# A change to a kernel

A Trainium2 kernel in Tile. Each change is traced through the code before it is run; then its result is given, and at the end why.

## The inputs

From the reference program:

~~~python
D_MODEL = 1024
BATCH = 1
SEQ = 256
DEPTH = 1
N_MIXERS = 4
NORM_EPS = 1e-6
NEG_INF = -1e30
F32 = jnp.float32
MOBA_HEADS = 16
MOBA_HEAD_DIM = D_MODEL // MOBA_HEADS
MOBA_BLOCK = 256
MOBA_TOPK = 3
MOBA_Q_CHUNK = 16
RWKV_HEAD_DIM = 64
RWKV_HEADS = D_MODEL // RWKV_HEAD_DIM
RWKV_DECAY_LORA = 64
RWKV_AAA_LORA = 64
RWKV_GATE_LORA = 160
RWKV_GN_EPS = 64e-5
RWKV_N_MIX = 6
SSD_D_INNER = 2 * D_MODEL
SSD_HEAD_DIM = 64
SSD_HEADS = SSD_D_INNER // SSD_HEAD_DIM
SSD_GROUPS = 4
SSD_STATE = 128
SSD_CONV = 4
SSD_CHUNK = 128
SSD_CONV_DIM = SSD_D_INNER + 2 * SSD_GROUPS * SSD_STATE
SSD_IN_DIM = SSD_D_INNER + SSD_CONV_DIM + SSD_HEADS
SSD_NORM_EPS = 1e-5
CONF_KERNEL = 31
CONF_LN_EPS = 1e-5
D_FF = 2816
FFN_CONV = 3
HEAD_DIM = 64
N_SB_HEADS = 8
N_FOX_HEADS = 8
SB_WIDTH = N_SB_HEADS * HEAD_DIM
FOX_WIDTH = N_FOX_HEADS * HEAD_DIM
MIX_WIDTH = SB_WIDTH + FOX_WIDTH
IN_WIDTH = 3 * SB_WIDTH + 3 * FOX_WIDTH + N_FOX_HEADS
BLOCK_Q = 128
N_MOD = 9
EPS = 1e-6
def setup_inputs(seed=0):
    out = dict(first_inputs(seed))
    for name, value in second_inputs(seed + 1).items():
        if name != "x":
            out[name + "_2"] = value
    return out
def setup_inputs(seed=0):
    import zlib
    import numpy as np
    out = dict(_drawn_inputs(seed))
    spreads = {}
    factors = {'norm_mix': 6.647,
     'norm_ffn': 3.605,
     'ffn_conv_b': 6.878,
     'b_mod_2': 3.667,
     'g_ffn1_2': 6.365,
     'g_mix_2': 4.587,
     'g_q_2': 8.0,
     'g_k_2': 8.0,
     'g_ffn2_2': 7.975}
    for name, (base, spread) in spreads.items():
        noise = np.random.default_rng([zlib.crc32(name.encode()), seed]).standard_normal(out[name].shape)
        drawn = base * np.exp(spread * noise) if base else spread * noise
        out[name] = jnp.asarray(drawn.astype(out[name].dtype))
    for name, factor in factors.items():
        out[name] = (out[name] * factor).astype(out[name].dtype)
    return out
~~~

## The kernel

This version passes the check below.

~~~python
from contextlib import ExitStack
import numpy as np
import concourse.bass as bass
import concourse.tile as tile
from concourse import mybir
from concourse.masks import make_identity
from concourse._compat import with_exitstack
F32 = mybir.dt.float32
F32R = mybir.dt.float32r
AF = mybir.ActivationFunctionType
ALU = mybir.AluOpType
AX = mybir.AxisListType
P = 128
T = 256
D = 1024
KT = D // P
NJ = 2816 // P
NPAIR = 8
PC = 1024
EPS = 1e-6
BIG = float(2.0**100)
def _stream():
    s = []
    for w in ("a", "b"):
        for p in range(NPAIR):
            s += [(w, "q", p), (w, "k", p)]
            if p == 2:
                s += [(w, "v", i) for i in range(4)]
            if p == V1_AFTER[w]:
                s += [(w, "v", i) for i in range(4, 8)]
        s += [(w, "o", p) for p in range(NPAIR)]
        for f in ("0", "1") if w == "a" else ("2",):
            for j in range(NJ):
                s += [(f, "g", j), (f, "u", j)]
                if j >= LAG:
                    s.append((f, "d", j - LAG))
            s += [(f, "d", j) for j in range(NJ - LAG, NJ)]
    return s
LAG = 3
V1_AFTER = {"a": 5, "b": 2}
PIECES = _stream()
NPIECES = len(PIECES)
PER_LOAD = 2
LOAD_AHEAD = 6
SPLIT_AHEAD = 4
SPLIT_DELAY = 100
SB_FOX = [0, 4, 1, 5, 2, 6, 3, 7]
VEC = {}
_off = 0
for _n, _w in (("nm", 8), ("nf", 8), ("nfin", 8), ("g1", 8), ("gm", 8), ("g2", 8), ("bmod", 72),
               ("gq", 4), ("gk", 4), ("cw0", 44), ("cw1", 44), ("cw2", 44), ("cb", 44), ("bf", 1)):
    VEC[_n] = (_off, _w)
    _off += _w
NVEC = _off
@with_exitstack
def block_kernel(ctx: ExitStack, tc: tile.TileContext, xT, vec, crep, wstream, wf, wmod, out):
    nc = tc.nc
    act, dve, pool, pe = nc.scalar, nc.vector, nc.gpsimd, nc.tensor
    const = ctx.enter_context(tc.tile_pool(name="const", bufs=1))
    work = ctx.enter_context(tc.tile_pool(name="work", bufs=2))
    wpool = ctx.enter_context(tc.tile_pool(name="wpool", bufs=3))
    psum = ctx.enter_context(tc.tile_pool(name="psum", bufs=2, space=bass.MemoryType.PSUM))
    uid = [0]
    def nm(s):
        uid[0] += 1
        return f"{s}_{uid[0]}"
    def ctile(shape, name, dt=F32):
        return const.tile(shape, dt, tag=name, name=name)
    def small(tag, shape, bufs=2):
        return work.tile(shape, F32, tag=tag, name=nm(tag), bufs=bufs)
    def dense_bank():
        return psum.tile([P, 512], F32, tag="dense", name=nm("dense"), bufs=2)
    def side_bank():
        return psum.tile([P, 512], F32, tag="side", name=nm("side"), bufs=2)
    def acc_bank(i):
        return psum.tile([P, 512], F32, tag=f"acc{i}", name=nm("acc"), bufs=1)
    def wt(n=512):
        return work.tile([P, 512], F32, tag="w", name=nm("w"), bufs=7)[:, 0:n]
    def pt(n=384):
        return work.tile([P, 384], F32R, tag="pt", name=nm("pt"), bufs=8)[:, 0:n]
    def f32(ap):
        return ap.bitcast(F32)
    def mm(o, lhsT, rhs, start=False, stop=False):
        tc.keep_in_program_order(pe.matmul(o, lhsT, rhs, start=start, stop=stop, skip_group_check=True))
    def mm3(o, sh, sl, mh, ml, start=False, stop=False):
        mm(o, sh, mh, start=start)
        mm(o, sh, ml)
        mm(o, sl, mh, stop=stop)
    def transpose(o, i):
        n = i.shape[0]
        tc.keep_in_program_order(pe.transpose(o, i, ident[0:n, 0:n]))
    side = []
    def later(n, fn):
        side.append([n, fn])
    def step(n):
        for t in side:
            t[0] -= n
        while True:
            due = [t for t in side if t[0] <= 0]
            if not due:
                return
            side.remove(due[0])
            due[0][1]()
    def hurry():
        step(max(1, min(t[0] for t in side)))
    vecs = ctile([P, NVEC], "vecs")
    nc.sync.dma_start(vecs, vec)
    x = ctile([P, KT, T], "x")
    nc.sync.dma_start(x[:, 0:4], xT[:, 0:4])
    def vcol(name, i=0, n=1):
        o = VEC[name][0] + i
        return vecs[:, o : o + n]
    index_of = {pc: i for i, pc in enumerate(PIECES)}
    raw, hi, lo = {}, {}, {}
    state = {"loaded": 0, "split": 0}
    def load_to(i):
        while state["loaded"] <= min(i, NPIECES - 1):
            n = state["loaded"]
            k = min(PER_LOAD, NPIECES - n)
            t = wpool.tile([P, PER_LOAD * PC], F32, tag="w32", name=nm("w32"), bufs=4)
            nc.sync.dma_start(t[:, : k * PC], wstream[:, n * PC : (n + k) * PC])
            for i_ in range(k):
                raw[PIECES[n + i_]] = t[:, i_ * PC : (i_ + 1) * PC]
            state["loaded"] += k
    def split_to(i):
        while state["split"] <= min(i, NPIECES - 1):
            pc = PIECES[state["split"]]
            load_to(state["split"])
            pr = tc.cur_priority
            tc.cur_priority = pr + SPLIT_DELAY
            h = wpool.tile([P, PC], F32R, tag="wh", name=nm("wh"), bufs=6)
            l = wpool.tile([P, PC], F32R, tag="wl", name=nm("wl"), bufs=6)
            act.copy(h, raw[pc])
            dve.tensor_tensor(out=l, in0=raw[pc], in1=f32(h), op=ALU.subtract)
            tc.cur_priority = pr
            hi[pc], lo[pc] = h, l
            state["split"] += 1
    def weights(pc):
        i = index_of[pc]
        load_to(i + LOAD_AHEAD)
        split_to(i + SPLIT_AHEAD)
        return hi[pc], lo[pc]
    load_to(1)
    nc.sync.dma_start(x[:, 4:8], xT[:, 4:8])
    load_to(3)
    wfs = ctile([P, KT, 8], "wfs")
    act.dma_start(wfs, wf)
    def big(tag, dt):
        return const.tile([P, 1536], dt, tag=tag, name=nm(tag), bufs=1)
    vh, vl = [None, None], [None, None]
    def v_alloc():
        for i in range(2):
            for lst, tag in ((vh, "va" if i == 0 else "vb"), (vl, "vc" if i == 0 else "vd")):
                lst[i] = big(tag, F32R).rearrange("p (t a f) -> p t a f", t=2, a=4)
                pool.memset(f32(lst[i][:, :, :, 64:128]), 0.0)
    ident = ctile([P, P], "ident")
    make_identity(nc, ident)
    identr = ctile([P, P], "identr", F32R)
    dve.tensor_copy(identr, ident)
    ones = ctile([P, P], "ones")
    pool.memset(ones, 1.0)
    mhalf = ctile([P, 8], "mhalf")
    pool.memset(mhalf, -0.5)
    cmask = ctile([P, T], "cmask")
    pool.memset(cmask, 0.0)
    pool.affine_select(out=cmask[:, P:T], in_=cmask[:, P:T], compare_op=ALU.is_ge,
                       fill=BIG, base=0, pattern=[[-1, P]], channel_multiplier=1)
    tmp = wt(P)
    pool.memset(tmp, 0.0)
    pool.affine_select(out=tmp, in_=tmp, compare_op=ALU.is_gt,
                       fill=-BIG, base=0, pattern=[[1, P]], channel_multiplier=-1)
    smask = ctile([P, P], "smask", F32R)
    dve.tensor_copy(smask, tmp)
    tmp2 = wt(T)
    pool.memset(tmp2, -1.0)
    pool.affine_select(out=tmp2[:, 0:P], in_=tmp2[:, 0:P], compare_op=ALU.is_ge,
                       fill=0.0, base=0, pattern=[[-1, P]], channel_multiplier=1)
    ntri = ctile([P, T], "ntri", F32R)
    dve.tensor_copy(ntri, tmp2)
    ctri = ctile([P, P], "ctri")
    pool.memset(ctri, 1.0)
    pool.affine_select(out=ctri, in_=ctri, compare_op=ALU.is_ge,
                       fill=0.0, base=0, pattern=[[1, P]], channel_multiplier=-1)
    hsel = ctile([P, 2], "hsel")
    pool.memset(hsel, 1.0)
    pool.affine_select(out=hsel[:, 0:1], in_=hsel[:, 0:1], compare_op=ALU.is_ge,
                       fill=0.0, base=63, pattern=[[0, 1]], channel_multiplier=-1)
    pool.affine_select(out=hsel[:, 1:2], in_=hsel[:, 1:2], compare_op=ALU.is_ge,
                       fill=0.0, base=-64, pattern=[[0, 1]], channel_multiplier=1)
    tmp3 = wt(8)
    pool.memset(tmp3, 0.0)
    for b in (0, -32):
        pool.affine_select(out=tmp3, in_=tmp3, compare_op=ALU.not_equal, fill=1.0, base=b,
                           pattern=[[-1, 8]], channel_multiplier=1)
    fsel = ctile([P, 8], "fsel", F32R)
    dve.tensor_copy(fsel, tmp3)
    ftr = ctile([P, T], "ftr", F32R)
    pool.memset(f32(ftr), 0.0)
    lf40 = ctile([P, 2, 40], "lf40")
    pool.memset(lf40, 0.0)
    gf2 = ctile([P, KT, 2], "gf2")
    pool.memset(gf2[:, :, 0], 1.0)
    pool.tensor_tensor(out=gf2[:, :, 1], in0=vcol("nfin", 0, 8), in1=vcol("nfin", 0, 8), op=ALU.mult)
    hh = ctile([P, KT, T + 2], "hh", F32R)
    hl = ctile([P, KT, T + 2], "hl", F32R)
    osto = ctile([P, 2, NPAIR, T], "osto", F32R)
    modacc = ctile([P, 72], "modacc")
    mod = ctile([P, 72], "mod")
    cst = {}
    mstate = {"loaded": 0, "done": 0}
    def mod_start(limit):
        mstate["limit"] = limit
        cst["c"] = big("vd", F32)[:, 0:D]
        act.dma_start(cst["c"], crep)
        act.activation(cst["c"], cst["c"], AF.Silu)
    def mod_load(to):
        while mstate["loaded"] < min(to, mstate["limit"]):
            i = mstate["loaded"]
            raw[("m", i)] = big(("va", "vb", "vc")[i % 3], F32)[:, 0:D]
            nc.sync.dma_start(raw[("m", i)], wmod[:, i])
            mstate["loaded"] += 1
    def mod_steps(j, j0, j1, total):
        if not j0 <= j <= j1:
            return
        n = j1 - j0 + 1
        for _ in range((j - j0 + 1) * total // n - (j - j0) * total // n):
            i = mstate["done"]
            mod_load(i + 3)
            tc.keep_in_program_order(
                dve.scalar_tensor_tensor(out=raw[("m", i)], in0=raw[("m", i)], scalar=1.0, in1=cst["c"],
                                         op0=ALU.mult, op1=ALU.mult, accum_out=modacc[:, i : i + 1]))
            mstate["done"] += 1
    def mod_vectors(s, gname):
        o = 24 * s
        dve.tensor_tensor(out=mod[:, o : o + 16], in0=modacc[:, o : o + 16],
                          in1=vcol("bmod", o, 16), op=ALU.add)
        a = ctile([P, 8], f"ga{s}")
        dve.scalar_tensor_tensor(out=a, in0=mod[:, o + 8 : o + 16], scalar=1.0, in1=vcol(gname, 0, 8),
                                 op0=ALU.add, op1=ALU.mult)
        return a, mod[:, o : o + 8]
    def mod_gate(s, f):
        o = 24 * s + 16
        dve.tensor_tensor(out=mod[:, o : o + 8], in0=modacc[:, o : o + 8],
                          in1=vcol("bmod", o, 8), op=ALU.add)
        g = ctile([P, 8], f"gate{s}")
        dve.tensor_scalar(g, mod[:, o : o + 8], 1.0, f, op0=ALU.add, op1=ALU.mult)
        return g
    def rstd(s):
        u = small("nu", [P, 2])
        dve.tensor_scalar(u, s, 1.0 / D, EPS, op0=ALU.mult, op1=ALU.add)
        r = small("nr", [P, 2])
        pool.tensor_tensor(out=r, in0=u, in1=mhalf[:, 0:2], op=ALU.pow)
        return r
    def spread_start(rs):
        dg = wt(T).rearrange("p (i q) -> p i q", i=2)
        for i in range(2):
            dve.tensor_scalar(dg[:, i], ones, rs[:, i : i + 1], None, op0=ALU.mult)
        return dg
    def spread_end(dg):
        r = side_bank()
        for i in range(2):
            transpose(r[:, i * P : (i + 1) * P], dg[:, i])
        row = small("row", [P, T])
        act.copy(row, r[:, 0:T])
        return row
    def raw_tile(k, g):
        act.activation(hh[:, k, 0:T], x[:, k], AF.Copy, scale=g[:, k : k + 1])
        dve.scalar_tensor_tensor(out=hl[:, k, 0:T], in0=x[:, k], scalar=g[:, k : k + 1],
                                 in1=f32(hh[:, k, 0:T]), op0=ALU.mult, op1=ALU.subtract)
    def apply_norm(row, g, shift):
        for k in range(KT):
            t = wt(T)
            dve.scalar_tensor_tensor(out=t, in0=x[:, k], scalar=g[:, k : k + 1], in1=row,
                                     op0=ALU.mult, op1=ALU.mult)
            if shift is None:
                act.copy(hh[:, k, 0:T], t)
                dve.tensor_tensor(out=hl[:, k, 0:T], in0=t, in1=f32(hh[:, k, 0:T]), op=ALU.subtract)
            else:
                act.activation(hh[:, k, 0:T], t, AF.Identity, bias=shift[:, k : k + 1])
                dve.scalar_tensor_tensor(out=hl[:, k, 0:T], in0=t, scalar=shift[:, k : k + 1],
                                         in1=f32(hh[:, k, 0:T]), op0=ALU.add, op1=ALU.subtract)
    def begin(g, shift, units, final_g=None):
        n = T if shift is None else T + 2
        if shift is not None:
            for i in range(2):
                act.copy(hh[:, :, T + i], shift)
                dve.tensor_tensor(out=hl[:, :, T + i], in0=shift, in1=f32(hh[:, :, T + i]), op=ALU.subtract)
        sb = side_bank()
        rows_, sq = [], []
        if final_g is None:
            total = wt(T)
            act.activation(total, x[:, 0], AF.Square)
            for k in range(1, KT):
                q = wt(T)
                act.activation(q, x[:, k], AF.Square)
                pool.tensor_tensor(out=total, in0=total, in1=q, op=ALU.add)
        def tiny(k):
            q = wt(T)
            act.activation(q, x[:, k], AF.Square)
            sq.append(q)
        def sums():
            if final_g is None:
                for i in range(2):
                    mm(sb[:, i : i + 1], total[:, i * P : (i + 1) * P], ones[:, 0:1], start=(i == 0), stop=True)
                dg = spread_start(rstd(sb[:, 0:2]))
                later(7, lambda: finish(dg, None))
                return
            s1 = sb[:, 0:4].rearrange("p (i n) -> p i n", i=2)
            r1 = rstd(s1[:, :, 0])
            u2 = small("u2", [P, 2], 1)
            dve.tensor_tensor(out=u2, in0=r1, in1=r1, op=ALU.mult)
            dve.tensor_tensor(out=u2, in0=s1[:, :, 1], in1=u2, op=ALU.mult)
            r2 = rstd(u2)
            r12 = small("r12", [P, 2], 1)
            dve.tensor_tensor(out=r12, in0=r2, in1=r1, op=ALU.mult)
            dg = spread_start(r12)
            later(10, lambda: finish(dg, spread_start(r1)))
        def finish(dg, dg1):
            rows_.append(spread_end(dg))
            if dg1 is not None:
                rows_.append(spread_end(dg1))
        if final_g is None:
            later(18, sums)
        us, banks = [], []
        for i, unit in enumerate(units):
            bs = [acc_bank(2 * i), acc_bank(2 * i + 1)] if i < 2 else [dense_bank(), dense_bank()]
            ws = [weights(pc) for pc in unit]
            for k in range(KT):
                if final_g is not None and i == 0:
                    tiny(k)
                c = slice(k * P, (k + 1) * P)
                for s in range(2):
                    mm3(bs[s][:, 0:n], ws[s][0][:, c], ws[s][1][:, c], hh[:, k, 0:n], hl[:, k, 0:n],
                        start=(k == 0), stop=(k == KT - 1))
                if final_g is not None and i == 0 and k > 0:
                    for kk in (k - 1, k) if k == KT - 1 else (k - 1,):
                        for t in range(2):
                            mm(sb[:, 2 * t : 2 * t + 2], sq[kk][:, t * P : (t + 1) * P], gf2[:, kk],
                               start=(kk == 0 and t == 0), stop=(kk == KT - 1))
                step(2)
            if final_g is not None and i == 0:
                sums()
            banks.append(bs)
        while not rows_:
            hurry()
        apply_norm(rows_[0], g, shift)
        for bs in banks:
            u = wt()
            for s in range(2):
                h = u[:, s * T : (s + 1) * T]
                dve.tensor_tensor(out=h, in0=bs[s][:, 0:T], in1=rows_[0], op=ALU.mult)
                if shift is not None:
                    c = small("wsh", [P, 1])
                    dve.tensor_copy(c, bs[s][:, T : T + 1])
                    act.activation(h, h, AF.Identity, bias=c)
            us.append(u)
        if final_g is not None:
            cst["row"] = rows_[1]
        return us
    def add_to_x(acc, gate, then=None):
        for m in range(KT):
            a = acc[m // 2][:, (m % 2) * T : (m % 2) * T + T]
            if gate is None:
                dve.tensor_tensor(out=x[:, m], in0=a, in1=x[:, m], op=ALU.add)
            else:
                dve.scalar_tensor_tensor(out=x[:, m], in0=a, scalar=gate[:, m : m + 1], in1=x[:, m],
                                         op0=ALU.mult, op1=ALU.add)
            if m % 2:
                then(m - 1)
                then(m)
    def proj_back(acc, pc, ah, al, first, last):
        wh, wl = weights(pc)
        for m in range(KT):
            o = acc[m // 2][:, (m % 2) * T : (m % 2) * T + T]
            c = slice(m * P, (m + 1) * P)
            mm3(o, wh[:, c], wl[:, c], ah, al, start=(first and m % 2 == 0), stop=last)
            step(1)
    def one_tile(b, s, pc):
        wh, wl = weights(pc)
        for k in range(KT):
            c = slice(k * P, (k + 1) * P)
            mm3(b[:, s * T : (s + 1) * T], wh[:, c], wl[:, c], hh[:, k, 0:T], hl[:, k, 0:T],
                start=(k == 0 and s == 0), stop=(k == KT - 1))
            step(1)
    def two_tiles(b, pa, pb):
        one_tile(b, 0, pa)
        one_tile(b, 1, pb)
    def ffn(f, g, shift, per_unit, final_g=None):
        us = begin(g, shift, [((f, "g", j), (f, "u", j)) for j in range(3)], final_g)
        pend = {}
        for j in range(NJ):
            if j < len(us):
                b = us[j]
            else:
                b = dense_bank() if j % 2 else side_bank()
                two_tiles(b, (f, "g", j), (f, "u", j))
            w = wt()
            sg, a = w[:, 0:T], w[:, T : 2 * T]
            ah, al = pt(T), pt(T)
            if f == "0":
                cc = wt().rearrange("p (s t) -> p s t", s=2)
                for s in range(2):
                    act.activation(cc[:, s], b[:, s * T : (s + 1) * T], AF.Identity,
                                   bias=vcol("cb", s * NJ + j), scale=vcol("cw2", s * NJ + j))
                for s in range(2):
                    for tap in (1, 2):
                        dve.scalar_tensor_tensor(
                            out=cc[:, s, tap:], in0=b[:, s * T : (s + 1) * T - tap],
                            scalar=vcol(f"cw{2 - tap}", s * NJ + j), in1=cc[:, s, tap:],
                            op0=ALU.mult, op1=ALU.add)
                act.activation(sg, cc[:, 0], AF.Silu)
                dve.tensor_tensor(out=a, in0=sg, in1=cc[:, 1], op=ALU.mult)
            else:
                act.activation(sg, b[:, 0:T], AF.Silu)
                dve.tensor_tensor(out=a, in0=b[:, T : 2 * T], in1=sg, op=ALU.mult)
            act.copy(ah, a)
            dve.tensor_tensor(out=al, in0=a, in1=f32(ah), op=ALU.subtract)
            per_unit(j)
            pend[j] = (ah, al)
            if j == LAG:
                acc = [acc_bank(i) for i in range(4)]
            if j >= LAG:
                proj_back(acc, (f, "d", j - LAG), *pend.pop(j - LAG), first=(j == LAG), last=False)
        for j in range(NJ - LAG, NJ):
            proj_back(acc, (f, "d", j), *pend.pop(j), first=False, last=(j == NJ - 1))
        return acc
    def v_chunk(w, c):
        bs = [dense_bank(), dense_bank()]
        for i in range(4):
            wh, wl = weights((w, "v", 4 * c + i))
            for t in range(2):
                b = bs[t]
                tk = slice(t * P, (t + 1) * P)
                for k in (2 * i, 2 * i + 1):
                    r = slice((k % 2) * 512, (k % 2) * 512 + 512)
                    mm(b, hh[:, k, tk], wh[:, r], start=(k == 0))
                    mm(b, hh[:, k, tk], wl[:, r])
                    mm(b, hl[:, k, tk], wh[:, r], stop=(k == KT - 1))
                    step(2)
        for t in range(2):
            src = bs[t].rearrange("p (a s f) -> p a s f", a=4, s=2)
            for s in range(2):
                oh = vh[c][:, t, :, s * 128 : s * 128 + 64]
                ol = vl[c][:, t, :, s * 128 : s * 128 + 64]
                act.copy(oh, src[:, :, s])
                dve.tensor_tensor(out=ol, in0=src[:, :, s], in1=f32(oh), op=ALU.subtract)
    def qk_tiles():
        return (work.tile([P, 2, T], F32R, tag="qkh", name=nm("qkh"), bufs=2),
                work.tile([P, 2, T], F32R, tag="qkl", name=nm("qkl"), bufs=2))
    def qk_plain(b, scale, done):
        qh, ql = qk_tiles()
        act.activation(qh[:, 0], b[:, 0:T], AF.Copy, scale=scale)
        act.copy(qh[:, 1], b[:, T : 2 * T])
        dve.scalar_tensor_tensor(out=ql[:, 0], in0=b[:, 0:T], scalar=scale, in1=f32(qh[:, 0]),
                                 op0=ALU.mult, op1=ALU.subtract)
        dve.tensor_tensor(out=ql[:, 1], in0=b[:, T : 2 * T], in1=f32(qh[:, 1]), op=ALU.subtract)
        later(8, lambda: done((qh, ql)))
    def qk_normed(b, fp, gq, gk, done):
        qk = work.tile([P, 512], F32, tag="qk32", name=nm("qk32"), bufs=1)
        sq = work.tile([P, 512], F32, tag="qsq", name=nm("qsq"), bufs=1)
        act.activation(sq, b, AF.Square)
        act.copy(qk, b)
        def sums():
            s = side_bank()
            for c in range(4):
                mm(s[:, 2 * c : 2 * c + 2], sq[:, c * P : (c + 1) * P], hsel, start=(c == 0), stop=True)
            u = small("hu", [P, 8])
            dve.tensor_scalar(u, s[:, 0:8], 1.0 / 64, EPS, op0=ALU.mult, op1=ALU.add)
            r = small("hr", [P, 8])
            pool.tensor_tensor(out=r, in0=u, in1=mhalf, op=ALU.pow)
            re = sq.rearrange("p (c f) -> p c f", c=8)
            dve.tensor_copy(re, r.unsqueeze(2).to_broadcast([P, 8, 64]))
            later(11, lambda: finish(re))
        def finish(re):
            rb = side_bank()
            for c in range(4):
                transpose(rb[:, c * P : (c + 1) * P], re[:, 2 * c : 2 * c + 2].rearrange("p a b -> p (a b)"))
            for i, g in ((0, gq), (1, gk)):
                dve.scalar_tensor_tensor(out=qk[:, i * T : (i + 1) * T], in0=qk[:, i * T : (i + 1) * T],
                                         scalar=g[:, fp : fp + 1], in1=rb[:, i * T : (i + 1) * T],
                                         op0=ALU.mult, op1=ALU.mult)
            qh, ql = qk_tiles()
            qf, lf = (t.rearrange("p a b -> p (a b)") for t in (qh, ql))
            act.copy(qf, qk)
            dve.tensor_tensor(out=lf, in0=qk, in1=f32(qf), op=ALU.subtract)
            later(8, lambda: done((qh, ql)))
        later(6, sums)
    def rows(s):
        return slice(64 * s, 64 * s + 64)
    att = {"n": 0, "late": False}
    def score_bank():
        if att["late"]:
            return dense_bank()
        att["n"] += 1
        return acc_bank(att["n"] % 4)
    def prob_bank():
        if att["late"]:
            return side_bank()
        att["n"] += 1
        return acc_bank(att["n"] % 4)
    def softmax_scores(qk):
        qh, ql = qk
        bs = [score_bank(), score_bank()]
        for t, (o, n) in enumerate(((0, P), (P, T))):
            tk = slice(t * P, (t + 1) * P)
            for i, (sq, sk) in enumerate(((qh, qh), (qh, ql), (ql, qh))):
                for s in range(2):
                    r = rows(s)
                    mm(bs[s][:, o : o + n], sq[r, 0, tk], sk[r, 1, 0:n], start=(t == 0 and i == 0), stop=(i == 2))
        return bs
    def softmax_probs(b, fq=None, fk=None):
        if fk is not None:
            mm(b[:, 0:P], fk, ftr[:, 0:P])
            mm(b[:, P:384], fk, ftr[:, 0:T], stop=True)
        sm = work.tile([P, 384], F32, tag="pr", name=nm("pr"), bufs=4)
        mn = small("mn", [P, 2], 4)
        for t, (o, n) in enumerate(((0, P), (P, T))):
            dve.tensor_tensor_reduce(sm[:, o : o + n], b[:, o : o + n], cmask[:, T - n : T], 1.0, 3.0e38,
                                     ALU.add, ALU.min, mn[:, t : t + 1])
        if fq is not None:
            mz = small("mz", [P, 2], 4)
            pool.tensor_tensor(out=mz, in0=mn, in1=fq, op=ALU.subtract)
            mn = small("mn2", [P, 2], 4)
            pool.tensor_tensor(out=mn, in0=mz, in1=fq, op=ALU.add)
        sums = small("sums", [P, 2], 4)
        for t, (o, n) in enumerate(((0, P), (P, T))):
            act.activation(sm[:, o : o + n], sm[:, o : o + n], AF.Exp, bias=mn[:, t : t + 1], scale=-1.0,
                           accum_out=sums[:, t : t + 1])
        rs = small("rs", [P, 2], 4)
        dve.reciprocal(rs, sums)
        for t, (o, n) in enumerate(((0, P), (P, T))):
            dve.tensor_scalar(sm[:, o : o + n], sm[:, o : o + n], rs[:, t : t + 1], None, op0=ALU.mult)
        return sm
    def split384(src):
        ph, pl = pt(), pt()
        act.copy(ph, src)
        dve.tensor_tensor(out=pl, in0=src, in1=f32(ph), op=ALU.subtract)
        return ph, pl
    def probs_transposed(prs):
        bs = [prob_bank() for _ in prs]
        for b, pr in zip(bs, prs):
            for i in range(3):
                transpose(b[:, i * P : (i + 1) * P], pr[:, i * P : (i + 1) * P])
        return [split384(b[:, 0:384]) for b in bs]
    def stick_scores(qk):
        qh, ql = qk
        bs = [score_bank(), score_bank()]
        for t, (o, n, q0) in enumerate(((0, T, 0), (T, P, P))):
            tk = slice(t * P, (t + 1) * P)
            for i, (sk, sq) in enumerate(((qh, qh), (qh, ql), (ql, qh))):
                for s in range(2):
                    r = rows(s)
                    mm(bs[s][:, o : o + n], sk[r, 1, tk], sq[r, 0, q0:T], start=(t == 0 and i == 0))
        out_ = []
        for b in bs:
            mm(b[:, 0:P], identr, smask)
            mm(b[:, T:384], identr, smask)
        for b in bs:
            az = wt(384)
            act.activation(az, b[:, 0:384], AF.Abs)
            act.activation(az, az, AF.Exp, scale=-1.0)
            act.activation(az, az, AF.Ln, bias=1.0)
            dve.scalar_tensor_tensor(out=az, in0=b[:, 0:384], scalar=0.0, in1=az, op0=ALU.max, op1=ALU.add)
            sh, sl = (work.tile([P, 384], F32R, tag="sp", name=nm("sp"), bufs=4) for _ in range(2))
            act.copy(sh, az)
            dve.tensor_tensor(out=sl, in0=az, in1=f32(sh), op=ALU.subtract)
            out_.append((b, (sh, sl)))
        return out_
    def stick_weights(scs):
        for b, v in scs:
            for u in v:
                mm(b[:, 0:384], ntri[:, 0:P], u)
                mm(b[:, P : 2 * P], ntri[:, P : 2 * P], u[:, T:384], stop=(u is v[1]))
        out_ = []
        for b, _ in scs:
            w = wt(384)
            act.activation(w, b[:, 0:384], AF.Exp)
            out_.append(split384(w))
        return out_
    def attend(pts, pair):
        c, a = pair // 4, pair % 4
        b = side_bank()
        for s, (ph, pl) in enumerate(pts):
            cs = slice(64 * s, 64 * s + 128)
            mm3(b[:, 0:T], vh[c][:, 0, a, cs], vl[c][:, 0, a, cs], ph[:, 0:T], pl[:, 0:T], start=(s == 0))
            mm3(b[:, P:T], vh[c][:, 1, a, cs], vl[c][:, 1, a, cs], ph[:, T:384], pl[:, T:384], stop=(s == 1))
        oh, ol = osto[:, 0, pair], osto[:, 1, pair]
        act.copy(oh, b[:, 0:T])
        dve.tensor_tensor(out=ol, in0=b[:, 0:T], in1=f32(oh), op=ALU.subtract)
    def attention(w, g, shift, order, qk_fn, score_fn, prob_fn, wait, have, extra=None):
        att["late"] = False
        ready, busy, scored, done = {}, [], set(), set()
        have.discard("v0")
        have.discard("v1")
        def launch():
            p = len(scored)
            if busy or p not in ready:
                return
            if not have.issuperset(wait[p][1]) or (p >= 6 and not att["late"]):
                later(2, launch)
                return
            qk = ready.pop(p)
            busy.append(p)
            sc = score_fn(p, qk)
            scored.add(p)
            later(wait[p][0], lambda: middle(p, sc))
        def middle(p, sc):
            pts = prob_fn(p, sc)
            later(wait[p][2], lambda: last(p, pts))
            busy.pop()
            launch()
        def last(p, pts):
            if f"v{order[p] // 4}" not in have:
                later(4, lambda: last(p, pts))
                return
            attend(pts, order[p])
            done.add(p)
        def chain(p, b):
            while p >= 2 and p - 2 not in scored:
                hurry()
            qk_fn(p, b, lambda qk: (ready.update({p: qk}), launch()))
        us = begin(g, shift, [((w, "q", p), (w, "k", p)) for p in range(3)])
        for p in range(2):
            chain(p, us[p])
        v_chunk(w, 0)
        have.add("v0")
        if extra is not None:
            extra()
        for p in range(2, NPAIR):
            if p < len(us):
                b = us[p]
            else:
                b = dense_bank()
                two_tiles(b, (w, "q", p), (w, "k", p))
            chain(p, b)
            if p == V1_AFTER[w]:
                v_chunk(w, 1)
                have.add("v1")
        while 5 not in scored or busy:
            hurry()
        att["late"] = True
        acc = [acc_bank(i) for i in range(4)]
        for o in range(NPAIR):
            while o not in done:
                hurry()
            proj_back(acc, (w, "o", o), osto[:, 0, order[o]], osto[:, 1, order[o]], first=(o == 0), last=(o == 7))
        return acc
    def moba(g):
        return attention(
            "a", g, None, list(range(NPAIR)),
            lambda p, b, done: qk_plain(b, -0.125, done),
            lambda p, qk: [softmax_probs(b) for b in softmax_scores(qk)],
            lambda p, prs: probs_transposed(prs),
            [(15, (), 8)] * NPAIR, set())
    def forget_prefix(fq, ready):
        wfh = work.tile([P, KT, 8], F32R, tag="wfh", name="wfh", bufs=1)
        wfl = work.tile([P, KT, 8], F32R, tag="wfl", name="wfl", bufs=1)
        act.copy(wfh, wfs)
        dve.tensor_tensor(out=wfl, in0=wfs, in1=f32(wfh), op=ALU.subtract)
        b = side_bank()
        for k in range(KT):
            mm3(b[0:8, 0:T], wfh[:, k], wfl[:, k], hh[:, k, 0:T], hl[:, k, 0:T], start=(k == 0), stop=(k == KT - 1))
        y = small("row", [P, T])[0:8]
        e = wt(T)[0:8]
        bf = vcol("bf")[0:8]
        act.activation(e, b[0:8, 0:T], AF.Abs, bias=bf)
        dve.tensor_scalar(y, b[0:8, 0:T], bf, 0.0, op0=ALU.add, op1=ALU.min)
        act.activation(e, e, AF.Exp, scale=-1.0)
        act.activation(e, e, AF.Ln, bias=1.0)
        dve.tensor_tensor(out=y, in0=y, in1=e, op=ALU.subtract)
        def turn():
            t = side_bank()
            for i in range(2):
                transpose(t[:, 8 * i : 8 * i + 8], y[:, i * P : (i + 1) * P])
            for c in (0, 32):
                dve.tensor_copy(lf40[:, :, c : c + 8], t[:, 0:16].rearrange("p (i h) -> p i h", i=2))
            later(4, cumulate)
        def cumulate():
            f = side_bank()
            mm(f[:, 0:8], ctri, lf40[:, 0, 0:8], start=True, stop=True)
            mm(f[:, 8:16], ones, lf40[:, 0, 0:8])
            mm(f[:, 8:16], ctri, lf40[:, 1, 0:8], stop=True)
            dve.tensor_copy(fq.rearrange("p i h -> p (i h)"), f[:, 0:16])
            g = side_bank()
            mm(g[0:40, 0:P], lf40[:, 0], ctri, start=True)
            mm(g[0:40, P:T], lf40[:, 0], ones)
            mm(g[0:40, P:T], lf40[:, 1], ctri, stop=True)
            th = work.tile([40, T], F32R, tag="fth", name="fth", bufs=1)
            act.copy(th, g[0:40, 0:T])
            act.copy(ftr[0:8], g[0:8, 0:T])
            dve.tensor_tensor(out=ftr[32:40], in0=g[32:40, 0:T], in1=f32(th[32:40]), op=ALU.subtract)
            later(5, ready)
        later(12, turn)
    def mixer(g, shift):
        gq = ctile([P, 4], "gqs")
        dve.tensor_scalar(gq, vcol("gq", 0, 4), -0.125, None, op0=ALU.mult)
        gk = vcol("gk", 0, 4)
        fq = small("fq", [P, 2, 8], 1)
        have = set()
        def qk_fn(p, b, done):
            h = SB_FOX[p]
            if h < 4:
                qk_plain(b, 0.125, done)
            else:
                qk_normed(b, h - 4, gq, gk, done)
        def score_fn(p, qk):
            h = SB_FOX[p]
            if h < 4:
                return stick_scores(qk)
            bs = softmax_scores(qk)
            hs = [2 * (h - 4) + s for s in range(2)]
            return [softmax_probs(bs[s], fq[:, :, hs[s]], fsel[:, hs[s] : hs[s] + 1].to_broadcast([P, P]))
                    for s in range(2)]
        def prob_fn(p, sc):
            return stick_weights(sc) if SB_FOX[p] < 4 else probs_transposed(sc)
        wait = [(18, (), 10) if h < 4 else (18, ("f",), 8) for h in SB_FOX]
        return attention("b", g, shift, SB_FOX, qk_fn, score_fn, prob_fn, wait, have,
                         lambda: forget_prefix(fq, lambda: have.add("f")))
    for k in range(KT):
        raw_tile(k, vcol("nm", 0, 8))
    v_alloc()
    acc = moba(vcol("nm", 0, 8))
    add_to_x(acc, None, lambda m: raw_tile(m, vcol("nf", 0, 8)))
    mod_start(64)
    acc = ffn("0", vcol("nf", 0, 8), None, lambda j: mod_steps(j, 2, 18, 16))
    ga, shift = mod_vectors(0, "g1")
    gfg = ctile([P, 8], "gfg")
    dve.tensor_tensor(out=gfg, in0=ga, in1=vcol("nfin", 0, 8), op=ALU.mult)
    add_to_x(acc, None, lambda m: raw_tile(m, gfg))
    def unit_of_ffn1(j):
        mod_steps(j, 3, 21, 48)
        if 4 <= j < 4 + KT:
            dve.scalar_tensor_tensor(out=x[:, j - 4], in0=x[:, j - 4], scalar=vcol("nfin", j - 4), in1=cst["row"],
                                     op0=ALU.mult, op1=ALU.mult)
    acc = ffn("1", gfg, shift, unit_of_ffn1, vcol("nfin", 0, 8))
    gate = mod_gate(0, 0.5)
    ga, shift = mod_vectors(1, "gm")
    add_to_x(acc, gate, lambda m: raw_tile(m, ga))
    v_alloc()
    tc.keep_in_program_order(act.preload_act_table_set("natural_log_exp_and_others"))
    acc = mixer(ga, shift)
    gate = mod_gate(1, 1.0)
    ga2, shift = mod_vectors(2, "g2")
    add_to_x(acc, gate, lambda m: raw_tile(m, ga2))
    mod_start(72)
    acc = ffn("2", ga2, shift, lambda j: mod_steps(j, 3, 18, 8))
    gate = mod_gate(2, 0.5)
    add_to_x(acc, gate, lambda m: nc.sync.dma_start(out[:, m - 1 : m + 1], x[:, m - 1 : m + 1]) if m % 2 else None)
def _feat(v):
    return np.ascontiguousarray(v.reshape(-1, P).T)
def _cols(w, c0):
    return w[:, c0 : c0 + P].reshape(KT, P, P).transpose(1, 0, 2).reshape(P, PC)
def layout(inputs):
    g = {k: np.asarray(v) for k, v in inputs.items()}
    xT = np.ascontiguousarray(g["x"][0].T.reshape(KT, P, T).transpose(1, 0, 2))
    cw = g["ffn_conv_w"][0]
    bf = np.zeros((P, 1), np.float32)
    bf[0:8, 0] = g["b_f_2"][0]
    vec = np.concatenate(
        [_feat(g["norm_mix"][0]), _feat(g["norm_ffn"][0]), _feat(g["norm_final"]), _feat(g["g_ffn1_2"][0]),
         _feat(g["g_mix_2"][0]), _feat(g["g_ffn2_2"][0]), _feat(g["b_mod_2"][0]), _feat(g["g_q_2"][0].reshape(-1)),
         _feat(g["g_k_2"][0].reshape(-1)), _feat(cw[0]), _feat(cw[1]), _feat(cw[2]), _feat(g["ffn_conv_b"][0]), bf],
        axis=1)
    crep = np.ascontiguousarray(np.broadcast_to(g["c_2"][0], (P, D)))
    wqkv, wo = g["moba_w_qkv"][0], g["moba_w_o"][0]
    win, wo2 = g["w_in_2"][0], g["w_o_2"][0]
    up0 = g["ffn_w_up"][0]
    ff = {
        "0": (up0[:, : NJ * P], up0[:, NJ * P :], g["ffn_w_down"][0]),
        "1": (g["w1_gate_2"][0], g["w1_up_2"][0], g["w1_down_2"][0]),
        "2": (g["w2_gate_2"][0], g["w2_up_2"][0], g["w2_down_2"][0]),
    }
    def vpiece(w, c0, i):
        return w[2 * i * P : (2 * i + 2) * P, c0 : c0 + 512].reshape(2, P, 512).transpose(1, 0, 2).reshape(P, PC)
    def piece(pc):
        w, kind, i = pc
        if w == "a":
            if kind == "v":
                return vpiece(wqkv, 2 * D + 512 * (i // 4), i % 4)
            if kind == "o":
                return wo[i * P : (i + 1) * P]
            return _cols(wqkv, (0 if kind == "q" else D) + i * P)
        if w == "b":
            if kind == "v":
                return vpiece(win, 1024 + 1536 * (i // 4), i % 4)
            h = SB_FOX[i]
            if kind == "o":
                return wo2[h * P : (h + 1) * P]
            base = (0 if kind == "q" else 512) + (h * P if h < 4 else 1536 + (h - 4) * P)
            return _cols(win, base)
        gate, up, down = ff[w]
        if kind == "d":
            return down[i * P : (i + 1) * P]
        return _cols(gate if kind == "g" else up, i * P)
    ws = np.empty((P, NPIECES * PC), np.float32)
    for n, pc in enumerate(PIECES):
        ws[:, n * PC : (n + 1) * PC] = piece(pc)
    wf = np.ascontiguousarray(win[:, 3072:3080].reshape(KT, P, 8).transpose(1, 0, 2))
    wmod = np.ascontiguousarray(g["w_mod_2"][0].T.reshape(72, P, D).transpose(1, 0, 2))
    return {"xT": xT, "vec": np.ascontiguousarray(vec), "crep": crep, "wstream": ws, "wf": wf, "wmod": wmod}
def kernel(**inputs):
    import concourse.bacc as _bacc
    import concourse.tile as _tile
    from concourse import mybir as _mybir
    from concourse.bass_utils import run_bass_kernel_spmd as _run
    nc = _bacc.Bacc("TRN2", target_bir_lowering=False, num_devices=1)
    arrays, args = {}, []
    for name, a in layout(inputs).items():
        arrays[f"in_{name}_dram"] = a
        args.append(nc.dram_tensor(f"in_{name}_dram", a.shape, _mybir.dt.from_np(a.dtype), kind="ExternalInput").ap())
    args.append(nc.dram_tensor("out_0_dram", (P, KT, T), _mybir.dt.float32, kind="ExternalOutput").ap())
    with _tile.TileContext(nc) as tc:
        block_kernel(tc, *args)
    r = _run(nc, [arrays], core_ids=[0])
    got = r.results[0]["out_0_dram"]
    return np.ascontiguousarray(got.transpose(2, 1, 0).reshape(1, T, D))
~~~

## The check

Each version is built for the chip and then run in the instruction-level simulator with its race detector on. The run must end, and the outputs must be finite and agree with the reference within bounds. A version can fail by a data race, a semaphore race, a deadlock, NaN or inf, wrong values, a read of memory that it has not written, or a refusal by the build. The simulator fills memory that was never written with NaN and refuses most reads of bytes that still belong to an earlier tile. Tile gives a tile its slot at its first write; tiles of one tag take their slots in the order in which the code first writes them, while other ready work may be reordered; a deadlock over slots is found when the kernel is built.

## Change 1, to the kernel above

~~~diff
--- before.py
+++ after.py
@@ -425,7 +425,7 @@
             proj_back(acc, (f, "d", j), *pend.pop(j), first=False, last=(j == NJ - 1))
         return acc
     def v_chunk(w, c):
-        bs = [dense_bank(), dense_bank()]
+        bs = [side_bank() if c == 0 else dense_bank(), side_bank()]
         for i in range(4):
             wh, wl = weights((w, "v", 4 * c + i))
             for t in range(2):
@@ -439,11 +439,9 @@
                     step(2)
         for t in range(2):
             src = bs[t].rearrange("p (a s f) -> p a s f", a=4, s=2)
-            for s in range(2):
-                oh = vh[c][:, t, :, s * 128 : s * 128 + 64]
-                ol = vl[c][:, t, :, s * 128 : s * 128 + 64]
-                act.copy(oh, src[:, :, s])
-                dve.tensor_tensor(out=ol, in0=src[:, :, s], in1=f32(oh), op=ALU.subtract)
+            oh, ol = (v[c][:, t].rearrange("p a (s f) -> p a s f", s=3)[:, :, 0:3:2] for v in (vh, vl))
+            act.copy(oh, src)
+            dve.tensor_tensor(out=ol, in0=src, in1=f32(oh), op=ALU.subtract)
     def qk_tiles():
         return (work.tile([P, 2, T], F32R, tag="qkh", name=nm("qkh"), bufs=2),
                 work.tile([P, 2, T], F32R, tag="qkl", name=nm("qkl"), bufs=2))
@@ -657,7 +655,7 @@
         wfl = work.tile([P, KT, 8], F32R, tag="wfl", name="wfl", bufs=1)
         act.copy(wfh, wfs)
         dve.tensor_tensor(out=wfl, in0=wfs, in1=f32(wfh), op=ALU.subtract)
-        b = side_bank()
+        b = dense_bank()
         for k in range(KT):
             mm3(b[0:8, 0:T], wfh[:, k], wfl[:, k], hh[:, k, 0:T], hl[:, k, 0:T], start=(k == 0), stop=(k == KT - 1))
         y = small("row", [P, T])[0:8]
~~~

### Trace

1. Hunks in order.
 - `v_chunk` allocation: for c=0 both banks come from tag `side` (bufs=2); for c=1 they are one `dense` and one `side`. Before, both were `dense`.
 - `v_chunk` evacuation: the `s` loop is merged, so one `act.copy` and one `dve.tensor_tensor` per t use 4-D views of `vh`/`vl` and of the PSUM bank.
 - `forget_prefix`: the first accumulation bank `b` moves from `side` to `dense`.

2. Evacuation views. `vh[c]` is [P, 2, 4, 192], since 1536 = 2·4·192. `[:, t]` gives [P, 4, 192], and the split with s=3 gives [P, 4, 3, 64]. `0:3:2` takes s=0 and 2, which are columns 0–63 and 128–191. The old slices `s * 128 : s * 128 + 64` name the same columns. `src` is [P, 4, 2, 64], so the shapes agree. Partitions come from dim 0 alone, later dims stay within the row, and the subtract has one PSUM input plus one SBUF input. The zeroed middle columns 64–127 are untouched. The hunk is equivalent.

3. `forget_prefix` on `dense`. It runs as `extra()` after `v_chunk(w, 0)`. The earlier dense tiles are the unit-2 pair from `begin`, read there by `dve.tensor_tensor(out=h, in0=bs[s][:, 0:T], ...)` and the `tensor_copy` into `c`. Those reads need rows already produced, so both slots become free. The new `b` is read by the Abs activation and the `tensor_scalar` that makes `y`; neither depends on a later dense tile. No cycle arises here.

4. `v_chunk` with c=0 takes both side slots. Question: does any callback inside its loop ask for a third side tile? Each (i, t, k) trip ends in `step(2)`, so there are 16 trips and 32 units of delay.

5. Mixer "a". `begin` drains its own callbacks through `while not rows_: hurry()`. `chain(0)` and `chain(1)` use `qk_plain`, which queues `done` at 8. At 8 units, `launch` for p=0 writes `score_bank()`, an `acc` tag since `late` is False. At 23, `middle` uses `prob_bank()`, also `acc`. `last` falls at 31, and there `if f"v{order[p] // 4}" not in have` holds, because `have.add("v0")` follows the call; it requeues without calling `attend`. No side tile is requested in "a", c=0.

6. c=1 in either mixer holds one side slot. `attend`, `qk_normed`'s `sums` and its `finish` each open one side bank, read it and let it go. `cumulate` opens `f` and then `g`, with `f` read by the `tensor_copy` before `g` is needed. The remaining slot can rotate, so this call closes by itself.

7. Mixer "b", c=0. `SB_FOX[1]` is 4, so `chain(1, us[1])` calls `qk_normed`, ending in `later(6, sums)`. `chain(0)` queues only `done` at 8. The `hurry` in `chain` is guarded by `p >= 2`, so no delay elapses before `v_chunk("b", 0)`. Trips:
 - i=0, t=0, k=0: three mm into bs[0], which takes side slot A; step 2, total 2.
 - i=0, t=0, k=1: total 4.
 - i=0, t=1, k=0: three mm into bs[1], which takes slot B; total 6, so `sums` is due and runs here.

8. `sums` does `s = side_bank()` and then `mm(s[:, 2 * c : 2 * c + 2], ...)`. That first write needs a side slot. Earlier side tiles (`begin`'s `sb` and the `spread_end` bank) can be finished, but A and B now belong to bs[0] and bs[1]. A tile's release depends on all its accessors. For bs[0] these include the matmuls of i=1..3 and the final `act.copy(oh, src)` and subtract, all issued after `sums`.

9. Could PE carry on with the v matmuls and run `sums` afterwards? Every matmul goes through `tc.keep_in_program_order(pe.matmul(...))`, so the remaining v matmuls stay behind the `s` matmul. The `s` matmul waits for a slot of bs[0] or bs[1]; that release waits for the remaining v matmuls; those wait behind the `s` matmul. The cycle is closed. In the old code bs were `dense`, and no callback in this window asks for a dense bank while `late` is False.

10. Weighing. The evacuation rewrite and the `forget_prefix` move hold up. The slot cycle in mixer "b" does not depend on timing, because the callback counts are fixed by the Python trace. Since it is a cycle over slots, the scheduler should find it while building, before any simulated value exists. The forecast is a deadlock over the `side` tag, at the first normed q/k pair inside `v_chunk("b", 0)`.

Verdict before the run: it deadlocks (chance of passing: 4 in 100).

### Result

The version deadlocked.

~~~text
DeadlockException: Deadlock detected!
Tile vd_1290_8317 (needed by I-8318, InstDMACopy from kernel.py::214) is waiting for a slot of tag 'vd' of pool 'const' (bufs=1); all of that tag's slots are held by vd_968_6543.
Tile vb_1377_8788 (needed by I-8789, InstDMACopy from kernel.py::220) is waiting for a slot of tag 'vb' of pool 'const' (bufs=1); all of that tag's slots are held by vb_967_6541.
Tile vc_1378_8790 (needed by I-8791, InstDMACopy from kernel.py::220) is waiting for a slot of tag 'vc' of pool 'const' (bufs=1); all of that tag's slots are held by vc_966_6539.
Tile va_1379_8792 (needed by I-8793, InstDMACopy from kernel.py::220) is waiting for a slot of tag 'va' of pool 'const' (bufs=1); all of that tag's slots are held by va_965_6537.
Tile side_1031_6857 (needed by I-6858, InstMatmult from kernel.py::84) is waiting for a slot of tag 'side' of pool 'psum' (bufs=2); all of that tag's slots are held by side_1026_6840, side_1027_6841.
Tile wh_1045_6924 (needed by I-6926, InstTensorCopy from kernel.py::133) is waiting for a slot of tag 'wh' of pool 'wpool' (bufs=6); all of that tag's slots are held by wh_1001_6715, wh_1003_6719, wh_1029_6844, wh_1042_6906, wh_989_6641, wh_991_6645.
Tile w32_1094_7189 (needed by I-7190, InstDMACopy from kernel.py::121) is waiting for a slot of tag 'w32' of pool 'wpool' (bufs=4); all of that tag's slots are held by w32_1028_6842, w32_1044_6922, w32_1065_7035, w32_1074_7102.
If the tiles on a line above must be live at the same time, raise bufs= for their tag or give some of them another tag.
  line 810, in kernel: with _tile.TileContext(nc) as tc:
~~~

## Trying a fix

Steps 7 to 9 found it: `side_1031_6857` is `s` in `sums`, whose matmul at line 84 waits while `side_1026_6840` and `side_1027_6841`, the two banks of `v_chunk("b", 0)`, hold both slots. The first bank must therefore be `dense`, as for c=1.

~~~diff
--- before.py
+++ after.py
@@ -426,5 +426,5 @@
         return acc
     def v_chunk(w, c):
-        bs = [side_bank() if c == 0 else dense_bank(), side_bank()]
+        bs = [dense_bank(), side_bank()]
         for i in range(4):
             wh, wl = weights((w, "v", 4 * c + i))
~~~

One side slot now rotates through `sums`, `finish`, `turn`, `cumulate` and `attend`; each bank's readers can finish without later v matmuls. The dense pair of unit 2 is read before `v_chunk`, so the new dense bank gets a slot, and `forget_prefix` finds one too. The other waiting tags look like followers of the side cycle. The remaining risk is the merged evacuation view, which the build had not simulated, but its columns match the old ones. Chance of passing: 92 in 100.

The patched version passed the check.

The pass confirms the cycle over `side`. The patch cures it: v matmuls no longer wait behind a tile that waits for them. "The first bank must therefore be `dense`" is too strong; moving bs[1] would also free a slot. Given up is the all-`side` c=0 pair, harmless in mixer "a". The views and the `forget_prefix` move passed only with it, neither tested alone, and the patched version was not run on a chip.

## Why change 1 failed

The rule comes from code and message together: a tile that stays open keeps its slot until its last accessor. When a new tile's first write precedes that accessor in the fixed PE order, another slot must be able to come free. Before the change both v banks were `dense`, so both `side` slots could rotate through the callbacks.

On a chip. The build stops while the instructions are being ordered, so no program exists and nothing reaches a chip.

The trace in hindsight. The forecast was right, and by the real cause. Steps 7 to 9 decided it.

Step 5 is false in three places. "drains its own callbacks through `while not rows_: hurry()`" is wrong: three q/k units of eight `step(2)` calls give 48 units of delay, `sums` comes at 18 and `finish` at 26, so `hurry` is not called. "At 23, `middle`" should be 24, and "`last` falls at 31" should be 32, since each step is 2. `v0` is still absent then, so the finding holds. Step 6 leaves out `turn`, which also takes a side bank.

The patched version keeps the evacuation views and the `dense` bank in `forget_prefix`, and its pass bears out steps 2 and 3 for the check.

To carry over. When a PSUM tile that stays open through a loop moves to another tag, list every deferred callback whose delay falls due inside that loop, for each caller, and at the first write of each tile of that tag that such a callback opens, count the slots held by tiles that still have an accessor behind that write in the fixed matmul order. One slot must remain that can come free.
